# A change to a kernel

A Trainium2 kernel in raw Bass. Each change is traced through the code before it is run; then its result is given, and at the end why.

## The inputs

From the reference program:

~~~python
D_MODEL = 1024
BATCH = 1
SEQ = 1024
DEPTH = 1
DEC_BATCH = 8
DEC_SEQ = 4
PAST_LEN = 8192
PAGE_SIZE = 128
D_MIX = D_MODEL
D_CONV = D_MIX // 2
D_LRU = D_MIX - D_CONV
CONV_GROUPS = 8
LRU_HEADS = 8
LRU_HEAD_DIM = D_LRU // LRU_HEADS
CONV_WIDTH = 31
LRU_CONV_WIDTH = 4
LRU_C = 8.0
D_FF = 2816
D_PLE = 256
D_IN = 2 * D_CONV + 2 * D_LRU
EPS = 1e-6
FFN_RES_WEIGHT = 0.5
kernel_name = "hymba_conformer_rglru_macaron_step"
~~~

The reference program's inputs, by name, type and shape:

~~~text
x_prompt: float32 [1, 1024, 1024]
x_sample: float32 [8, 4, 1024]
cache_conv: float32 [1, 8, 30, 512]
state_lru_conv: float32 [1, 8, 3, 512]
state_lru_h: float32 [1, 8, 512]
p_prompt: float32 [1, 1, 1024, 256]
p_sample: float32 [1, 8, 4, 256]
ffn1_pre_g: float32 [1, 1024]
ffn1_post_g: float32 [1, 1024]
ffn1_w_gu: float32 [1, 1024, 5632]
ffn1_w_down: float32 [1, 2816, 1024]
mix_pre_g: float32 [1, 1024]
mix_post_g: float32 [1, 1024]
w_in: float32 [1, 1024, 2048]
conv_w: float32 [1, 31, 512]
conv_b: float32 [1, 512]
conv_norm_g: float32 [1, 512]
lru_conv_w: float32 [1, 4, 512]
lru_conv_b: float32 [1, 512]
lru_wa: float32 [1, 8, 64, 64]
lru_ba: float32 [1, 512]
lru_wx: float32 [1, 8, 64, 64]
lru_bx: float32 [1, 512]
lru_lambda: float32 [1, 512]
w_out: float32 [1, 1024, 1024]
ffn2_pre_g: float32 [1, 1024]
ffn2_post_g: float32 [1, 1024]
ffn2_w_gu: float32 [1, 1024, 5632]
ffn2_w_down: float32 [1, 2816, 1024]
ple_norm_g: float32 [1, 1024]
ple_w_gate: float32 [1, 1024, 1024]
ple_w_proj: float32 [1, 256, 1024]
ple_post_g: float32 [1, 1024]
~~~

## The kernel

This version passes the check below. Parts that the changes do not touch are left out, as marked.

~~~python
from contextlib import ExitStack
import concourse.bass as bass
from concourse import mybir
F32 = mybir.dt.float32
F32R = mybir.dt.float32r
ALU = mybir.AluOpType
ACT = mybir.ActivationFunctionType
P = 128
D = 1024
KT = D // P
FF = 2816
NJ = 4
# ... lines 13 to 17 left out
C = TOK // NC
# ... lines 19 to 27 left out
G = 2
NI = FF // P // G
# ... lines 30 to 34 left out
STEP = NC * (2 * G + KT)
# ... lines 36 to 44 left out
def out_tiles(c):
    return [2 * (n % 4) + t for n in OUT_UNITS[c] for t in range(2)]
PLE_SEQ = [(c, n) for c in range(NC) for n in OUT_UNITS[c]]
def ring_plan():
    at, n = {}, 0
    def put(*key):
        nonlocal n
        at[key if len(key) > 1 else key[0]] = n
        n += 1
    def put_ple(c, v, ts):
        for t in ts:
            put("ple", c, v % 4, t)
    for c in range(NC):
        for k in range(KT):
            put("xT", c, k)
        if c == 0:
            put("params")
        n += 4
    at["ffn", 0] = n - 4 * NC
    assert n == at["ffn", 0] + 4 * NC
    n = at["ffn", 0] + NI * STEP
    for c in range(NC):
        for t in range(4):
            put("vg", c, t)
    for u in (2, 3, 4, 5):
        for c in range(NC):
            for t in range(2):
                put("in", u, c, t)
    for c in range(NC):
        for t in range(2):
            put("in", 6, c, t)
    put("state")
    for c in range(NC):
        for t in range(2):
            put("in", 7, c, t)
    for c in range(NC):
        for m in out_tiles(c):
            put("wout", c, m)
    at["ffn", 1] = n
    n += NI * STEP
    for u in PLE_SEQ[:2]:
        put_ple(*u, (0, 1))
    for c in range(NC):
        for k in range(PT):
            put("pT", c, k)
# ... lines 90 to 99 stand in the diff
NORMS = ([("pre1", c, KT) for c in range(NC)]
         + [(n, c, KT) for c in range(NC) for n in ("post1", "pre2")]
         + [("conv", c, NJ) for c in range(NC)]
         + [(n, c, KT) for c in range(NC) for n in ("post2", "pre3")]
         + [(n, c, KT) for c in range(NC) for n in ("post3", "pre4")]
         + [("post4", c, KT) for c in range(NC)])
NORM = {(n, c): i for i, (n, c, _) in enumerate(NORMS)}
TILES = [t for _, _, t in NORMS]
BEHIND = [i for i, (n, _, _) in enumerate(NORMS) if not n.startswith("pre")]
# ... lines 109 to 116 stand in the diff
    at, n = {}, 0
    first = NORM["conv", 0]
    def norm(i):
        nonlocal n
        at["norm", i], at["spread", i] = n, n + 1
        n += 2
    for i in CHAIN[:first]:
        norm(i)
    for p, slots in enumerate(PAIR_SLOTS):
# ... lines 126 to 132 left out
    for i in CHAIN[first:]:
        norm(i)
    return at
RING, RING_N = ring_plan()
AUX = aux_plan()
WIDE0 = {"ffn1": 0, "mix": 2 * NI, "ffn2": 2 * NI + 16, "ple": 4 * NI + 16}
N_WIDE = WIDE0["ple"] + 8
def gate_at(f, i, c):
    if isinstance(i, int) and i == 0 and f == 0:
        return RING["ffn", f] + 4 * c - KT * (NC - 1 - c)
    if isinstance(i, int) and i == 0 and c == NC - 1:
        return RING["ffn", f] + (4 + KT) * c
    return RING["ffn", f] + 4 * c
def down_at(f, i, c):
    if isinstance(i, int) and i == 0 and f == 1 and c < NC - 1:
        return RING["ffn", f] + 4 * (NC - 1) + KT * c
    return RING["ffn", f] + 4 * NC + KT * c
EARLY = 5
def gate_tile(f, i, c, t):
    if isinstance(i, int) and (f, i, c) == (1, 0, 2):
        return RING["ffn", f] + 4 * 2 + KT + EARLY + t
    if isinstance(i, int) and i == NI - 1:
        return RING["ffn", f] + ((0, 1, 2, 3), (4, 13, 14, 15), (16, 25, 26, 27))[c][t]
    return gate_at(f, i, c) + t
def down_tile(f, i, c, m):
    if isinstance(i, int) and (f, i, c) == (1, 0, 1) and m >= EARLY:
        return RING["ffn", f] + 4 * 3 + KT + m
    if isinstance(i, int) and i == NI - 1:
        return RING["ffn", f] + (5, 17, 28)[c] + m
# ... lines 162 to 164 left out
def build(nc, a, out):
    ctx = ExitStack()
    with ctx:
# ... lines 168 to 287 left out
        psum_free = sem("psum_free")
# ... lines 289 to 291 left out
        wide_hi = sem("wide_hi")
# ... lines 293 to 391 left out
        def _(sp_eng):
# ... lines 393 to 417 left out
            def store(n):
                c, q = divmod(n, 3)
                w, r0 = min(P, C - P * q), C * c + P * q
                eng.wait_ge(psum_free, RING["yT", c, 2 * q + 1] + 1)
# ... lines 422 to 454 left out
            for g, name in enumerate(("lru_wa", "lru_wx")):
                w = a[name][0].rearrange("(j two) r n -> two r j n", two=2)
                for half in range(2):
                    eng.dma_start(gate_raw[64 * half:64 * half + 64, g, :, 64 * half:64 * half + 64],
                                  w[half]).then_inc(gate_in, 16)
# ... lines 460 to 501 left out
        def _(eng):
# ... lines 503 to 532 left out
            eng.wait_ge(psum_full, RING["ffn", 0] + NI * STEP)
# ... lines 534 to 536 left out
            eng.wait_ge(sq_done, SQ0[NORM["pre2", 2] + 1])
# ... lines 538 to 550 left out
        def _(eng):
            def bank(n, ncols=C):
                if n >= BANKS:
                    eng.wait_ge(psum_free, n - BANKS + 1)
                return ps[:, n % BANKS, 0:ncols]
# ... lines 556 to 564 left out
            def tile_product(dst, s, t, c, mid=None, xs=(x_hi, x_lo)):
                for k in range(KT):
                    wh, wl = wide(s, k, t)
                    mm = passes(dst, wh, wl, xs[0][:, k, cols(c)], xs[1][:, k, cols(c)],
                                k == 0, k == KT - 1)
                    if k == KT - 1:
                        mm.then_inc(psum_full, 1)
                    if mid:
                        mid(k)
# ... lines 574 to 583 left out
            def norm_sum(name, c):
                i = NORM[name, c]
                n = AUX["norm", i]
                eng.wait_ge(add_done, ADD0[i + 1])
                if n >= 2:
                    eng.wait_ge(aux_free, n - 1)
                for q in range(3):
                    t0 = min(P * q, C - P)
                    mm = eng.matmul(ps_aux[:, n % 2, q:q + 1], ssum[:, i % 2, t0:t0 + P],
                                    ones[:, 0:1], start=True, stop=True)
                mm.then_inc(aux_full, 1)
            def norm_spread(name, c):
                i = NORM[name, c]
                n = AUX["spread", i]
                eng.wait_ge(inv_done, POS[i] + 1)
                eng.wait_ge(aux_free, n - 1)
                for q in range(3):
                    w = min(P, C - P * q)
                    mm = eng.matmul(ps_aux[:, n % 2, P * q:P * q + w],
                                    std[:, 4 + q:5 + q].broadcast_to([P, P]), ident[:, P - w:P],
                                    start=True, stop=True)
                mm.then_inc(aux_full, 1)
            def down_products(f, i, c, ms=range(KT), mid=None):
                Q = NI * NC * G * f
                eng.wait_ge(a_lo_done, i * (NC * G) + (Q + 2 * c + 2))
                for m in ms:
                    off = down_tile(f, i, c, m)
                    bank_at(i * STEP, off)
                    dst = ps[:, off % BANKS, 0:C]
                    for t in range(G):
                        sl = slice(t * D + m * P, t * D + m * P + P)
                        mm = passes(dst, wd_hi[:, sl], wd_lo[:, sl], a_hi[:, t, cols(c)],
                                    a_lo[:, t, cols(c)], t == 0, t == G - 1)
                    mm.then_inc(psum_full, 1)
                    if mid:
                        mid(m)
            SPECS = [(0, 0), (0, 1), (1, 0), (1, 1)]
            def gate_products(f, i, c, mid=None, ts=range(4)):
                for t in ts:
                    s, h = SPECS[t]
                    if c == 0 and h == 0:
                        wide_ready(f, i, s)
                    off = gate_tile(f, i, c, t)
                    bank_at(i * STEP, off)
                    tile_product(ps[:, off % BANKS, 0:C], s, h, c, mid and (lambda k: mid(c, t, k)))
            def wide_ready(f, i, s):
                eng.wait_ge(wide_lo, i * 4 + (2 * WIDE0[f"ffn{f + 1}"] + 2 * (s + 1)))
            def down_ready(f, i):
                eng.wait_ge(down_lo, i + (NI * f + 1))
            def ffn_step(f, i):
                for c in range(NC):
                    gate_products(f, i, c)
                down_ready(f, i)
                for c in range(NC):
                    down_products(f, i, c)
            def ffn_first(f, x0, mid):
                for c in range(NC):
                    eng.wait_ge(x_lo_done, x0 + PAIRS * (c + 1))
                    gate_products(f, 0, c, mid=mid)
                    if c == 1:
                        down_ready(f, 0)
                        down_products(f, 0, 0)
                        down_products(f, 0, 1, range(EARLY))
                down_products(f, 0, 1, range(EARLY, KT))
                down_products(f, 0, 2)
            def ffn_last(f, post, pre):
                i = NI - 1
                def in_gates(c, t, k):
                    if (c, t, k) == (1, 1, 4):
# ... lines 653 to 665 stand in the diff
                down_products(f, i, 0)
# ... lines 667 to 675 stand in the diff
                    w = min(P, C - P * q)
                    mm = eng.transpose(dst[:, P * q:P * q + w],
                                       src(3 * c + q)[0:w, k * P:k * P + P], ident[0:w, 0:w])
                mm.then_inc(psum_full, 1)
            eng.wait_ge(const_ready, 4)
            for c in range(NC):
# ... lines 682 to 684 left out
                if c == 0:
                    eng.wait_ge(rows_in, 16 * (len(VECTORS) + 3))
                    dst = bank(RING["params"], 512)
# ... lines 688 to 696 left out
                norm_sum("pre1", c)
# ... lines 698 to 700 left out
                norm_spread("pre1", c)
                start_products(gate_at(0, 0, c) + 3, SPECS[3:], c)
            down_ready(0, 0)
            for c in range(NC):
                down_products(0, 0, c)
            with eng.Fori(1, NI - 1) as i:
                ffn_step(0, i)
            ffn_last(0, "post1", "pre2")
            def vg_group(c, ns, mid=None):
                dsts = [bank(RING["vg", c, n]) for n in ns]
                for k in range(KT):
# ... lines 712 to 719 left out
                    if mid:
                        mid(k)
            def second_norms(k):
                if k == 6:
                    norm_sum("pre2", 1)
                if k == 7:
                    norm_spread("pre2", 1)
# ... lines 727 to 736 stand in the diff
                if n == 2:
                    eng.wait_ge(wide_lo, 2 * (WIDE0["mix"] + 2))
                tile_product(bank(RING["vg", 0, n]), n // 2, n % 2, 0)
            vg_group(1, (0, 1, 2, 3), second_norms)
            vg_group(2, (0, 1))
            vg_group(2, (2, 3), third_norms)
            def lru_gates(x):
                j, c, t = lru_tile(x)
                for g, which in enumerate("ri"):
                    n = AUX[which, x]
                    eng.wait_ge(aux_free, n - 1)
# ... lines 748 to 758 stand in the diff
                j, s = divmod(t, CSLOT)
                n = AUX["conv", t]
                eng.wait_ge(aux_free, n - 1)
                if s == 0:
# ... lines 763 to 765 left out
                for cc in range(CG):
                    dst = ps_aux[:, n % 2, cc * NOUT:cc * NOUT + NOUT]
                    for back in range(2):
                        mm = eng.matmul(dst, toep(t)[:, cc, back, :],
# ... lines 770 to 776 stand in the diff
                if c == 0:
                    eng.wait_ge(wide_lo, 2 * (WIDE0["mix"] + u + 1))
                for t in range(2):
                    tile_product(bank(RING["in", u, c, t]), u % 2, t, c)
# ... lines 781 to 787 left out
            def gelu_hook(n):
                if n % 4 == 3:
                    norm_sum("conv", n // 4)
                if n % 4 == 0 and n:
                    norm_spread("conv", n // 4 - 1)
            in_unit(6, gelu_hook)
# ... lines 794 to 799 left out
            in_unit(7, lambda n: gelu_hook(n + 6))
            def out_unit(c, n):
                v = WIDE0["mix"] + 8 + n
# ... lines 803 to 806 left out
                for t in range(2):
                    at = 2 * OUT_UNITS[c].index(n) + t
                    tile_product(bank(RING["wout", c, 2 * (n % 4) + t]), v % 2, t, c,
                                 lambda k: out_norms(c, at, k), (y_hi, y_lo))
            def out_norms(c, at, k):
                if (c, at, k) == (0, 0, 7):
                    norm_spread("conv", 2)
                if (c, at, k) == (1, 0, 5):
                    norm_sum("post2", 0)
                if (c, at, k) == (1, 1, 4):
                    norm_spread("post2", 0)
                if (c, at, k) == (2, 0, 6):
                    norm_sum("post2", 1)
                if (c, at, k) == (2, 1, 5):
                    norm_spread("post2", 1)
                if (c, at, k) == (2, 3, 2):
                    norm_sum("pre3", 0)
                if (c, at, k) == (2, 4, 2):
                    norm_spread("pre3", 0)
# ... lines 826 to 828 left out
            def first_norms(c, t, k):
                if (c, t, k) == (1, 0, 0):
                    norm_sum("pre3", 1)
                if (c, t, k) == (1, 0, 5):
                    norm_spread("pre3", 1)
# ... lines 834 to 850 left out
            def ple_gates(c, n, mid=None):
# ... lines 852 to 855 left out
                for t in range(2):
                    tile_product(bank(RING["ple", c, n % 4, t]), v % 2, t, c,
                                 mid and (lambda k: mid(t, k)))
            def ple_proj(c, n):
                q = n % 4
                for t in range(2):
                    dst = bank(RING["ple", c, q, 2 + t])
# ... lines 863 to 867 left out
            def ple_unit(s, mid=None):
                ple_gates(*PLE_SEQ[s], mid)
                ple_proj(*PLE_SEQ[s])
            def to_tokens(c):
                for q in range(3):
                    w = min(P, C - P * q)
                    for half in range(2):
                        n = RING["yT", c, 2 * q + half]
                        eng.wait_ge(psum_free, n - BANKS + 1)
                        for k in range(4):
                            kk = 4 * half + k
                            eng.wait_ge(y_fin, PAIRS * c + kk // 2 + 1)
                            mm = eng.transpose(ps[0:w, n % BANKS, k * P:k * P + P],
                                               acc[:, kk, C * c + P * q:C * c + P * q + w],
                                               ident[:, :])
                        mm.then_inc(psum_full, 1)
# ... lines 884 to 890 left out
            ple_unit(2)
            ple_unit(3)
            def fifth(t, k):
                if (t, k) == (0, 3):
                    norm_sum("pre4", 1)
                if (t, k) == (1, 1):
                    norm_spread("pre4", 1)
                if (t, k) == (1, 7):
                    norm_sum("post3", 2)
            def ninth(t, k):
                if (t, k) == (0, 3):
                    norm_sum("pre4", 2)
                if (t, k) == (1, 1):
                    norm_spread("pre4", 2)
                if (t, k) == (1, 6):
                    norm_sum("post4", 0)
            ple_unit(4, fifth)
            ple_unit(5, lambda t, k: (t, k) == (0, 2) and norm_spread("post3", 2))
            ple_unit(6)
# ... lines 910 to 920 stand in the diff
            to_tokens(2)
        @block.scalar
        def _(eng):
# ... lines 924 to 928 left out
            def split_half(v, h, s=None, gain=None, last_use=None):
                if s is None:
                    s, gain = v % 2, wide_gain(v)
                if last_use is None and v >= 2:
                    last_use = wide_last_use(v - 2)
                if last_use is not None and h == 0:
                    eng.wait_ge(psum_full, last_use)
                eng.wait_ge(raw_in[h], v * 16 + 16)
                if gain is None:
                    sl = slice(h * HALF, (h + 1) * HALF)
                    eng.activation(w_hi[s][:, sl], raw[:, sl], ACT.Copy).then_inc(wide_hi, 1)
                    return
                for k in range(4 * h, 4 * h + 4):
                    sl = slice(k * WIDE, (k + 1) * WIDE)
                    ins = eng.activation(w_hi[s][:, sl], raw[:, sl], ACT.Copy, scale=vec(gain, k))
                ins.then_inc(wide_hi, 1)
            def split_wide(v):
                for h in range(2):
                    split_half(v, h)
            def split_down(d, last_use=None):
                if last_use is not None:
                    eng.wait_ge(psum_full, last_use)
                eng.wait_ge(rawd_in, d * 16 + 16)
                eng.activation(wd_hi[:, :], rawd[:, :], ACT.Copy).then_inc(down_hi, 1)
# ... lines 953 to 965 left out
            def root(name, c):
                i = NORM[name, c]
                n = AUX["norm", i]
                eng.wait_ge(aux_full, n + 1)
                if i > 0:
                    eng.wait_ge(inv_done, POS[i])
                eng.activation(std[:, 0:3], ps_aux[:, n % 2, 0:3], ACT.Sqrt,
                               scale=1.0 / (P * TILES[i]), bias=eps_t[:, :]).then_inc(aux_free, 1)
            def spread(name, c):
                i = NORM[name, c]
                n = AUX["spread", i]
                eng.wait_ge(aux_full, n + 1)
                eng.activation(rstd_tile(i), ps_aux[:, n % 2, 0:C], ACT.Copy).then_inc(aux_free, 1)
# ... lines 979 to 996 left out
            def hidden_hi(f, i, c, h):
                R, Q = RING["ffn", f], NI * NC * G * f
                eng.wait_ge(prod_done, NC * G * i + (Q + 2 * c + h + 1))
                if not isinstance(i, int) or i:
                    eng.wait_ge(psum_full, STEP * i + (R - STEP + 4 * NC + KT * (c + 1)))
# ... lines 1002 to 1020 left out
            def halves(f, i):
                def next_half(s, h):
                    V = WIDE0[f"ffn{f + 1}"]
                    if isinstance(i, int) and i == NI - 1:
                        split_half(V + 2 * NI + s, h)
                    else:
                        split_half(i * 2 + (V + 2 + s), h, s, f"ffn{f + 1}_pre_g",
                                   i * STEP + (gate_tile(f, i, 2, 1 + 2 * s) + 1))
                return next_half
            def down_hi_part(f, i):
                split_down(i + NI * f, None if isinstance(i, int) and i == 0
                           else i * STEP + RING["ffn", f])
# ... lines 1033 to 1039 left out
            def post_square(f, post, c, m):
                square(NORM[post, c], m, acc_tile(c, m)[:, 0, :], psum_free,
                       (NI - 1) * STEP + down_tile(f, NI - 1, c, m) + 1)
            def ffn_last(f, post, pre, x0):
                i = NI - 1
                half = halves(f, i)
                def pair(c, q):
                    apply_pair(pre, c, x0, acc_tile, q)
# ... lines 1048 to 1053 left out
                for m in range(KT):
                    post_square(f, post, 0, m)
                root(post, 0)
                if f == 0:
                    eng.wait_ge(taps_out, 16 * 2 * NJ)
                spread(post, 0)
                silu(f, i, 1, 1)
                pair(0, 0)
                hidden_hi(f, i, 1, 0)
                hidden_hi(f, i, 1, 1)
                pair(0, 1)
                silu(f, i, 2, 0)
# ... lines 1066 to 1082 stand in the diff
                    n, r0 = (P, C * c + P * q) if q < 2 else (C - 2 * P, C * c + 2 * P)
                    if c == 2 and q == 2:
                        n = LAST - 2 * P
                        eng.dma_start(x_in8[n:n + NB * DEC, 0, :],
# ... lines 1087 to 1091 left out
            for c in range(NC):
                for k in range(KT):
# ... lines 1094 to 1096 left out
                    square(NORM["pre1", c], k, ps[:, n % BANKS, 0:C])
                if c == 0:
                    eng.wait_ge(half_done, 1)
                    split_wide(0)
                    split_wide(1)
                root("pre1", c)
                spread("pre1", c)
# ... lines 1104 to 1110 left out
            for j in range(NJ):
                for half in range(2):
                    first = rev[:, j, 2 * BLK * half + BLK - 1:2 * BLK * half + BLK]
                    rows_of = bass.AP(tensor=first.tensor, offset=first.offset,
                                      ap=[first.ap[0], [-1, BLK], [1, BLK]])
                    eng.dma_start(toep_dram[P * j:P * j + P, half, :, :], rows_of
# ... lines 1117 to 1119 left out
            ffn_last(0, "post1", "pre2", 0)
# ... lines 1121 to 1129 left out
                eng.wait_ge(psum_free, ring_n + 1)
                eng.activation(glu[:, b, :], glu[:, b, :], ACT.Sigmoid).then_inc(sig_done, 1)
            def glu_batch(c):
                for t in range(2):
# ... lines 1134 to 1140 stand in the diff
            pre2_pair(1, 3)
            for m in range(KT):
                post_square(0, "post1", 2, m)
            root("pre2", 1)
            spread("pre2", 1)
            root("post1", 2)
            spread("post1", 2)
            pre2_pair(2, 0)
# ... lines 1149 to 1158 stand in the diff
            split_wide(WIDE0["mix"] + 3)
            def conv_evict(t):
                j, s = divmod(t, CSLOT)
                n = AUX["conv", t]
# ... lines 1163 to 1170 left out
            split_wide(WIDE0["mix"] + 4)
# ... lines 1172 to 1174 left out
            split_wide(WIDE0["mix"] + 5)
# ... lines 1176 to 1205 left out
            for p, slots in enumerate(PAIR_SLOTS):
# ... lines 1207 to 1210 left out
                if p == NC:
                    split_wide(WIDE0["mix"] + 6)
# ... lines 1213 to 1271 left out
                square(NORM["post2", c], at, oc_tile(c, m)[:, 0, :], psum_free,
                       RING["wout", c, m] + 1)
            def pre3_pair(c, q):
                apply_pair("pre3", c, 3 * PAIRS, oc_tile, q)
# ... lines 1276 to 1303 left out
            for at, m in enumerate(out_tiles(2)):
                oc_copy(2, m)
                if at == 0:
                    root("post2", 1)
                if at == 1:
                    split_wide(OUT0 + 6)
                    spread("post2", 1)
                if at == 2:
                    root("pre3", 0)
                    pre3_pair(1, 0)
                if at == 3:
                    split_wide(OUT0 + 7)
                    spread("pre3", 0)
                if at == 4:
                    pre3_pair(1, 1)
                if at == 5:
                    split_wide(WIDE0["ffn2"])
                    pre3_pair(1, 2)
            split_wide(WIDE0["ffn2"] + 1)
# ... lines 1323 to 1333 left out
            def hook(c, at):
                if (c, at) == (0, "g1"):
                    root("pre3", 1)
                    spread("pre3", 1)
                    down_hi_part(1, 0)
                if (c, at) == (0, "u0"):
                    root("post2", 2)
                if (c, at) == (0, "lo"):
                    spread("post2", 2)
                if (c, at) == (1, "u0"):
                    pre3_pair(2, 0)
                if (c, at) == (1, "lo"):
# ... lines 1346 to 1353 left out
                        first_down(1, m)
                    root("pre3", 2)
                    spread("pre3", 2)
            ffn_step(1, 0, hook)
# ... lines 1358 to 1366 stand in the diff
            def gate_unit(s):
                gates(s)
                next_split(s)
            def next_split(s):
# ... lines 1371 to 1379 stand in the diff
                for q in range(3):
                    w, n = min(P, C - P * q), 3 * c + q
                    if n >= 2:
                        eng.wait_ge(y_out[n % 2], 16 * (n // 2))
                    for half in range(2):
                        k = RING["yT", c, 2 * q + half]
                        eng.wait_ge(psum_full, k + 1)
                        if q + half == 0:
                            eng.wait_ge(psum_free, k)
                        eng.activation(y_stage[0:w, n % 2, 512 * half:512 * half + 512],
# ... lines 1390 to 1402 stand in the diff
            pre4_pair(1, 3)
            gate_unit(3)
            for m in range(KT):
                post_square(1, "post3", 2, m)
            root("pre4", 1)
            spread("pre4", 1)
            gates(4)
            root("post3", 2)
            next_split(4)
            spread("post3", 2)
            for q in range(4):
                pre4_pair(2, q)
                if q < 3:
                    gate_unit(5 + q)
# ... lines 1417 to 1433 stand in the diff
            stage_out(2)
        @block.vector
        def _(eng):
# ... lines 1437 to 1444 left out
            def bank(n):
                eng.wait_ge(psum_full, n + 1)
                return ps[:, n % BANKS, 0:C]
# ... lines 1448 to 1467 left out
            def split_half(v, h):
                for k in range(4 * h, 4 * h + 4):
                    split_tile(v, k)
            def split_wide(v):
                for h in range(2):
                    split_half(v, h)
            def split_down(d):
                eng.wait_ge(down_hi, d + 1)
                eng.tensor_tensor(wd_lo[:, :], rawd[:, :], f32(wd_hi[:, :]), ALU.subtract
                                  ).then_inc(down_lo, 1)
            def add_square(i, m):
                eng.wait_ge(sq_done, SQ0[i] + m + 1)
                if ADD0[i] + m - 1 > 0:
                    eng.wait_ge(add_done, ADD0[i] + m - 1)
                eng.tensor_tensor(ssum[:, i % 2, :], ssum[:, i % 2, :], sq[:, (ADD0[i] + m - 1) % SQ, :],
                                  ALU.add
                                  ).then_inc(add_done, 1)
            def add_squares(name, c):
                i = NORM[name, c]
                for m in range(1, TILES[i]):
                    add_square(i, m)
            def invert(name, c):
                i = NORM[name, c]
                eng.wait_ge(aux_free, AUX["norm", i] + 1)
                if i:
                    eng.wait_ge(aux_full, AUX["spread", CHAIN[POS[i] - 1]] + 1)
                eng.reciprocal(std[:, 4:7], std[:, 0:3]).then_inc(inv_done, 1)
            def rstd(name, c):
                i = NORM[name, c]
                eng.wait_ge(aux_free, AUX["spread", i] + 1)
                return rstd_tile(i)
            def apply_pair(post, c, x0, src, gain, pre, q, mid=None):
# ... lines 1500 to 1511 left out
                eng.tensor_tensor(two, two, f32(x_lo[:, m:m + 2, cols(c)]), ALU.add
                                  ).then_inc(x_new if pre else y_fin, 1)
# ... lines 1514 to 1578 left out
            def down(f, i, c, m):
                off = down_tile(f, i, c, m)
                src = bank_at(i * STEP, off)
                if isinstance(i, int) and i == 0:
                    eng.tensor_copy(acc[:, m, cols(c)], src).then_inc(psum_free, 1)
                    return
                before = down_at(f, None, c) + m - STEP
                eng.wait_ge(psum_free, STEP * i + (before + 1))
                eng.tensor_tensor(acc[:, m, cols(c)], src, acc[:, m, cols(c)], ALU.add
                                  ).then_inc(psum_free, 1)
            def ffn_step(f, i, hook=None):
                for c in range(NC):
                    hidden_chunk(f, i, c, tiles(f, i), hook and (lambda at: hook(c, at)))
                    if c == 0:
                        split_down(i + NI * f)
                down_sums(f, i)
            def down_sums(f, i):
                for c in range(NC):
                    for m in range(KT):
                        down(f, i, c, m)
# ... lines 1599 to 1607 left out
            def ffn_last(f, post, pre, x0):
                i = NI - 1
                def pair(c, q, mid=None):
                    apply_pair(post, c, x0, acc_tile, half_gain(f), pre, q, mid)
# ... lines 1612 to 1623 left out
                split_down(i + NI * f)
# ... lines 1625 to 1629 left out
                for m in range(KT):
                    down(f, i, 0, m)
                    if m > 1:
                        add_square(NORM[post, 0], m - 1)
                add_square(NORM[post, 0], KT - 1)
                take(1, 1)
                invert(post, 0)
                pair(0, 0)
                take(1, 2)
                pair(0, 1, last_up)
                low(1)
                take(2, 0)
                for m in range(KT):
                    down(f, i, 1, m)
                    if m == 2:
                        pair(0, 2)
# ... lines 1646 to 1664 stand in the diff
                        n = RING["pT", c, k]
                        eng.wait_ge(pt_hi, PT * c + k + 1)
                        eng.tensor_tensor(a_lo[:, k, cols(c)], ps[:, n % BANKS, 0:C],
                                          f32(a_hi[:, k, cols(c)]), ALU.subtract
                                          ).then_inc(psum_free, 1)
            def vectors():
# ... lines 1671 to 1680 left out
                for f in range(2):
                    g0 = ROW[f"ffn{f + 1}_post_g"]
# ... lines 1683 to 1707 left out
            for c in range(NC):
                i = NORM["pre1", c]
                for k in range(KT):
# ... lines 1711 to 1716 left out
                    if k:
                        add_square(i, k)
                if c == 0:
                    vectors()
                    split_wide(0)
                    split_wide(1)
                invert("pre1", c)
                hidden_chunk(0, 0, c, tiles(0, 0),
                             lambda at: (c, at) == (2, "g0") and split_down(0))
# ... lines 1726 to 1730 left out
            ffn_last(0, "post1", "pre2", 0)
# ... lines 1732 to 1746 left out
            def value(n, c, j):
                put_g(c, j, bank(n), rstd("pre2", c))
            def glu_gate(n, c, j):
                b = glu_n[0] % 2
                src = bank(n)
                if glu_n[0] >= 2:
                    eng.wait_ge(glu_done, glu_n[0] - 1)
                eng.tensor_tensor(glu[:, b, :], src, rstd("pre2", c), ALU.mult
# ... lines 1755 to 1775 left out
                    glu_mult(2 * c + j, c, j)
            def post1_pair(c, q):
                apply_pair("post1", c, 0, acc_tile, half_gain(0), "pre2", q)
            eng.wait_ge(psum_full, RING["vg", 0, 0] + 1)
# ... lines 1780 to 1786 stand in the diff
            post1_pair(1, 3)
            glu_mults(0)
            for m in range(1, KT):
                add_square(NORM["post1", 2], m)
                if m == 4:
                    invert("pre2", 1)
            values(1)
# ... lines 1794 to 1804 stand in the diff
            eng.wait_ge(psum_full, RING["ffn", 0] + NI * STEP)
            eng.memset(gate_raw[:, :, :, :], 0.0).then_inc(gate_zero, 1)
            def to_blocks(j):
                eng.wait_ge(glu_done, 6 * (j // 2 + 1))
# ... lines 1809 to 1831 left out
            split_wide(WIDE0["mix"] + 3)
# ... lines 1833 to 1837 left out
            split_wide(WIDE0["mix"] + 4)
# ... lines 1839 to 1843 left out
            split_wide(WIDE0["mix"] + 5)
            def lru_front(x):
# ... lines 1846 to 1856 left out
                src = bank(RING["in", 4 + x // 6, c, t])
                r = rstd("pre2", c)
# ... lines 1859 to 1959 left out
                eng.tensor_tensor(ge[:, n % 2, :], src, rstd("pre2", c), ALU.mult
                                  ).then_inc(psum_free, 1)
# ... lines 1962 to 2012 left out
            split_wide(WIDE0["mix"] + 9)
# ... lines 2014 to 2016 left out
            def out_pair(c, q):
                apply_pair("post2", c, 3 * PAIRS, oc_tile, mix_gain, "pre3", q)
            OUT0 = WIDE0["mix"] + 8
            split_wide(OUT0 + 2)
            split_wide(OUT0 + 3)
            add_squares("post2", 0)
            invert("post2", 0)
            out_pair(0, 0)
            split_wide(OUT0 + 4)
            out_pair(0, 1)
            split_wide(OUT0 + 5)
            out_pair(0, 2)
            out_pair(0, 3)
            add_squares("post2", 1)
            invert("post2", 1)
            split_wide(OUT0 + 6)
            out_pair(1, 0)
            invert("pre3", 0)
            split_wide(OUT0 + 7)
            out_pair(1, 1)
            split_wide(WIDE0["ffn2"])
            out_pair(1, 2)
            split_wide(WIDE0["ffn2"] + 1)
            def hook(c, at):
                if (c, at) == (0, "g0"):
                    out_pair(1, 3)
                if (c, at) == (0, "g1"):
                    for m in range(1, KT):
                        add_square(NORM["post2", 2], m)
                        if m == 4:
                            invert("pre3", 1)
                if (c, at) == (0, "u1"):
                    invert("post2", 2)
                if (c, at) == (0, "lo"):
                    split_down(NI)
# ... lines 2052 to 2055 left out
            eng.wait_ge(psum_free, RING["ffn", 1])
            for c in range(NC):
                if c == 2:
                    out_pair(2, 2)
                    out_pair(2, 3)
                    invert("pre3", 2)
                    eng.wait_ge(psum_free, gate_tile(1, 0, 2, 0))
                hidden_chunk(1, 0, c, tiles(1, 0), lambda at: hook(c, at))
            for m in range(EARLY, KT):
                down(1, 0, 1, m)
            for m in range(KT):
                down(1, 0, 2, m)
                tiles(1, 0)(1, m)
# ... lines 2069 to 2077 stand in the diff
            def gated(s):
                c, n = PLE_SEQ[s]
                for t in range(2):
                    src = bank(RING["ple", c, n % 4, 2 + t])
                    eng.wait_ge(gate_sig, 2 * s + t + 1)
                    z = acc[:, 2 * (n % 4) + t, cols(c)]
                    eng.tensor_tensor(z, src, z, ALU.mult).then_inc(psum_free, 1)
            def next_split(s):
                c, n = PLE_SEQ[s]
                if c == 2 and n < 6 or c < 2 and n not in OUT_UNITS[c + 1]:
                    split_wide(WIDE0["ple"] + n + 2)
            def ple_unit(s):
                gates(s)
                gated(s)
                next_split(s)
            def finish(c, q):
# ... lines 2094 to 2106 stand in the diff
            post3_pair(1, 2)
            ple_unit(2)
            post3_pair(1, 3)
            ple_unit(3)
            for m in range(1, KT):
# ... lines 2112 to 2142 stand in the diff
def lru_tile(x):
    u, r = divmod(x, 6)
    c, t = divmod(r, 2)
    return 2 * u + t, c, t
# ... lines 2147 to 2156 left out
def kernel(**inputs):
# ... lines 2158 to 2167 left out
    for i, (name, shape) in enumerate(_OUTS):
# ... lines 2169 to 2172 left out
~~~

## The check

Each version is built for the chip and then run in the instruction-level simulator with its race detector on. The run must end, and the outputs must be finite and agree with the reference within bounds. A version can fail by a data race, a semaphore race, a deadlock, NaN or inf, wrong values, a read of memory that it has not written, or a refusal by the build. The simulator fills memory that was never written with NaN and refuses most reads of bytes that still belong to an earlier tile. The race detector takes semaphore waits and drains, with what follows from them, as order. Queue order serves between TensorE's matmuls and transposes, except in the row-tile case below; on another engine it does not order a compute instruction's write after an earlier compute instruction's read, whatever the distance. It also counts as data races, when nothing orders them, two engines on one PSUM bank and 32-partition quadrant, reads included; two matmuls from different row tiles of one tiling mode into one bank and quadrant; and two Pool instructions in which different Q7 cores both read or both write the same 16 partitions, the cores being counted from each operand's start partition. A wait on an engine's compute instruction covers its earlier compute instructions. Most reads of SBUF or PSUM bytes last written under another tensor's name are refused, padding included.

## Change 1, to the kernel above

~~~diff
--- before.py
+++ after.py
@@ -90,10 +90,13 @@
     for u in PLE_SEQ[:2]:
         put_ple(*u, (2, 3))
     for c, v in PLE_SEQ[2:]:
-        put_ple(c, v, range(4))
-        if c == 2 and v >= 6:
-            for s in range(6):
-                put("yT", v - 6, s)
+        for t in range(4):
+            put_ple(c, v, (t,))
+            if (c, v, t) == (2, 7, 0):
+                for s in range(6):
+                    put("yT", 0, s)
+    for s in range(6):
+        put("yT", 1, s)
     for s in range(6):
         put("yT", 2, s)
     return at, n
@@ -109,8 +112,7 @@
 SQ0 = [sum(TILES[:i]) for i in range(len(TILES) + 1)]
 ADD0 = [sum(t - 1 for t in TILES[:i]) for i in range(len(TILES) + 1)]
 CHAIN = list(range(len(NORMS)))
-for _a, _b in (("pre2", "post1"), ("pre3", "post2"), ("pre4", "post3")):
-    CHAIN[NORM[_a, 0]], CHAIN[NORM[_b, 1]] = NORM[_b, 1], NORM[_a, 0]
+CHAIN[NORM["pre3", 0]], CHAIN[NORM["post2", 1]] = NORM["post2", 1], NORM["pre3", 0]
 POS = {i: n for n, i in enumerate(CHAIN)}
 PAIR_SLOTS = ((0, 1), (2, 3, 4), (5, 6, 7), (8, 9, 10), (11, 12, 13), (14, 15))
 def aux_plan():
@@ -653,13 +655,11 @@
                         norm_sum(post, 0)
                     if (c, t, k) == (1, 2, 1):
                         norm_spread(post, 0)
+                    if (c, t, k) == (2, 3, 4):
+                        norm_sum(pre, 0)
                 def in_downs(m):
-                    if m == 1:
+                    if m == 2:
                         norm_spread(post, 1)
-                    if m == 3:
-                        norm_sum(pre, 0)
-                    if m == 7:
-                        norm_spread(pre, 0)
                 gate_products(f, i, 0)
                 gate_products(f, i, 1, ts=(0,))
                 down_ready(f, i)
@@ -667,9 +667,11 @@
                 gate_products(f, i, 1, in_gates, (1, 2, 3))
                 gate_products(f, i, 2, ts=(0,))
                 down_products(f, i, 1)
-                gate_products(f, i, 2, ts=(1, 2, 3))
+                gate_products(f, i, 2, in_gates, (1, 2, 3))
+                norm_spread(pre, 0)
+                down_products(f, i, 2, (0,))
                 norm_sum(post, 1)
-                down_products(f, i, 2, mid=in_downs)
+                down_products(f, i, 2, range(1, KT), in_downs)
             def to_features(src, n, c, k):
                 dst = bank(n)
                 for q in range(3):
@@ -727,10 +729,8 @@
                     norm_sum("post1", 2)
                     norm_spread("post1", 2)
             def third_norms(k):
-                if k == 2:
+                if k == 4:
                     norm_sum("pre2", 2)
-                if k == 6:
-                    norm_spread("pre2", 2)
             eng.wait_ge(wide_lo, 2 * (WIDE0["mix"] + 1))
             eng.wait_ge(x_lo_done, PAIRS)
             for n in range(4):
@@ -748,11 +748,12 @@
                     passes(ps_aux[:, n % 2, 0:C], gw_hi[:, g, j, :], gw_lo[:, g, j, :],
                            xc_hi[:, x % 2, :], xc_lo[:, x % 2, :], True, True
                            ).then_inc(aux_full, 1)
-            def in_unit(u, behind=None):
+            def in_unit(u, behind=None, mid=None):
                 eng.wait_ge(wide_lo, 2 * (WIDE0["mix"] + u + 1))
                 for c in range(NC):
                     for t in range(2):
-                        tile_product(bank(RING["in", u, c, t]), u % 2, t, c)
+                        tile_product(bank(RING["in", u, c, t]), u % 2, t, c,
+                                     mid and (lambda k: mid(c, t, k)))
                         if behind:
                             behind(2 * c + t)
             def conv_slot(t):
@@ -770,7 +771,7 @@
                                         gt(j)[:, 1 - back:1 - back + NOUT, CG * s + cc],
                                         start=back == 0, stop=back == 1)
                 mm.then_inc(aux_full, 1)
-            in_unit(2)
+            in_unit(2, mid=lambda c, t, k: (c, t, k) == (0, 0, 1) and norm_spread("pre2", 2))
             in_unit(3)
             for p, slots in enumerate(PAIR_SLOTS):
                 u, c = 4 + p // NC, p % NC
@@ -910,11 +911,9 @@
             ple_unit(7)
             ple_unit(8, ninth)
             ple_unit(9, lambda t, k: (t, k) == (0, 3) and norm_spread("post4", 0))
-            norm_sum("post4", 1)
-            ple_unit(10)
-            to_tokens(0)
-            norm_spread("post4", 1)
-            ple_unit(11)
+            tenth = {(0, 2): norm_sum, (1, 2): norm_spread}
+            ple_unit(10, lambda t, k: (t, k) in tenth and tenth[t, k]("post4", 1))
+            ple_unit(11, lambda t, k: (t, k) == (0, 7) and to_tokens(0))
             norm_sum("post4", 2)
             norm_spread("post4", 2)
             to_tokens(1)
@@ -1066,17 +1065,21 @@
                 pair(0, 2)
                 half(0, 0)
                 pair(0, 3)
+                for m in range(3):
+                    post_square(f, post, 1, m)
                 silu(f, i, 2, 1)
-                for m in range(KT):
-                    post_square(f, post, 1, m)
-                root(post, 1)
+                root(pre, 0)
+                post_square(f, post, 1, 3)
                 hidden_hi(f, i, 2, 0)
                 hidden_hi(f, i, 2, 1)
+                for m in range(4, KT):
+                    post_square(f, post, 1, m)
+                spread(pre, 0)
+                half(0, 1)
+                root(post, 1)
                 spread(post, 1)
-                root(pre, 0)
-                half(0, 1)
-                spread(pre, 0)
                 half(1, 0)
+                pair(1, 0)
                 half(1, 1)
             for c in range(NC):
                 for q in range(3):
@@ -1134,7 +1137,6 @@
                     sigmoid_glu(2 * c + t, RING["vg", c, 2 + t])
             def pre2_pair(c, q):
                 apply_pair("pre2", c, 0, acc_tile, q)
-            pre2_pair(1, 0)
             pre2_pair(1, 1)
             glu_batch(0)
             pre2_pair(1, 2)
@@ -1149,10 +1151,9 @@
             glu_batch(1)
             for q in range(1, 4):
                 pre2_pair(2, q)
+            split_wide(WIDE0["mix"] + 2)
             root("pre2", 2)
-            split_half(WIDE0["mix"] + 2, 0)
             spread("pre2", 2)
-            split_half(WIDE0["mix"] + 2, 1)
             glu_batch(2)
             eng.wait_ge(gate_in, 64)
             eng.activation(gw_hi[:, :, :, :], gate_raw[:, :, :, :], ACT.Copy).then_inc(gw_hi_done, 1)
@@ -1358,9 +1359,9 @@
             with eng.Fori(1, NI - 1) as i:
                 ffn_step(1, i)
             ffn_last(1, "post3", "pre4", 6 * PAIRS)
-            def gates(s):
+            def gates(s, ts=(0, 1)):
                 c, n = PLE_SEQ[s]
-                for t in range(2):
+                for t in ts:
                     eng.wait_ge(psum_free, RING["ple", c, n % 4, t] + 1)
                     z = acc[:, 2 * (n % 4) + t, cols(c)]
                     eng.activation(z, z, ACT.Sigmoid).then_inc(gate_sig, 1)
@@ -1371,9 +1372,10 @@
                 c, n = PLE_SEQ[s]
                 if c == 2 and n < 6 or c < 2 and n not in OUT_UNITS[c + 1]:
                     split_wide(WIDE0["ple"] + n + 2)
-            def z_squares(c):
+            def z_squares(c, ms=range(KT)):
                 i = NORM["post4", c]
-                for b, m in enumerate(out_tiles(c)):
+                for b in ms:
+                    m = out_tiles(c)[b]
                     square(i, b, acc[:, m, cols(c)], psum_free,
                            RING["ple", c, m // 2, 2 + m % 2] + 1)
             def stage_out(c):
@@ -1390,13 +1392,12 @@
                                        ps[0:w, k % BANKS, :], ACT.Copy).then_inc(psum_free, 1)
             def pre4_pair(c, q):
                 apply_pair("pre4", c, 6 * PAIRS, acc_tile, q)
+            split_down(2 * NI, RING["ffn", 1] + NI * STEP)
             gates(0)
-            pre4_pair(1, 0)
+            pre4_pair(1, 1)
             next_split(0)
-            split_down(2 * NI, RING["ffn", 1] + NI * STEP)
             gates(1)
             p_to_features()
-            pre4_pair(1, 1)
             next_split(1)
             pre4_pair(1, 2)
             gate_unit(2)
@@ -1417,17 +1418,20 @@
             z_squares(0)
             root("pre4", 2)
             spread("pre4", 2)
-            gate_unit(8)
+            gates(8)
             root("post4", 0)
+            next_split(8)
             spread("post4", 0)
             z_squares(1)
             gate_unit(9)
             root("post4", 1)
+            spread("post4", 1)
             gate_unit(10)
+            z_squares(2, range(6))
+            gates(11, (0,))
             stage_out(0)
-            spread("post4", 1)
-            gate_unit(11)
-            z_squares(2)
+            gates(11, (1,))
+            z_squares(2, (6, 7))
             root("post4", 2)
             spread("post4", 2)
             stage_out(1)
@@ -1646,19 +1650,30 @@
                     if m == 5:
                         pair(0, 3)
                 take(2, 1)
-                add_squares(post, 1)
+                add_square(NORM[post, 1], 1)
+                add_square(NORM[post, 1], 2)
                 take(2, 2)
                 take(2, 3)
+                invert(pre, 0)
                 close(2)
+                add_square(NORM[post, 1], 3)
+                add_square(NORM[post, 1], 4)
                 low(2)
-                invert(post, 1)
+                for m in (5, 6, 7):
+                    add_square(NORM[post, 1], m)
                 for k in range(KT):
                     tiles(f, i)(0, k)
-                invert(pre, 0)
-                for m in range(KT):
+                    if k == 3:
+                        invert(post, 1)
+                for m in range(3):
+                    down(f, i, 2, m)
+                pair(1, 0)
+                for m in range(3, 6):
                     down(f, i, 2, m)
                 for k in range(KT):
                     tiles(f, i)(1, k)
+                for m in (6, 7):
+                    down(f, i, 2, m)
             def p_to_features():
                 for c in range(NC):
                     for k in range(PT):
@@ -1780,7 +1795,6 @@
             eng.memset(gsrc[0][:, SEQ:], 0.0)
             eng.memset(gsrc[1][:, SEQ:], 0.0)
             values(0)
-            post1_pair(1, 0)
             post1_pair(1, 1)
             glu_gates(0)
             post1_pair(1, 2)
@@ -1794,11 +1808,12 @@
             glu_gates(1)
             invert("post1", 2)
             post1_pair(2, 0)
+            post1_pair(2, 1)
             glu_mults(1)
-            for q in range(1, 4):
-                post1_pair(2, q)
+            post1_pair(2, 2)
+            post1_pair(2, 3)
+            split_wide(WIDE0["mix"] + 2)
             invert("pre2", 2)
-            split_wide(WIDE0["mix"] + 2)
             values(2)
             glu_gates(2)
             glu_mults(2)
@@ -2069,9 +2084,9 @@
             with eng.Fori(1, NI - 1) as i:
                 ffn_step(1, i)
             ffn_last(1, "post3", "pre4", 6 * PAIRS)
-            def gates(s):
+            def gates(s, ts=(0, 1)):
                 c, n = PLE_SEQ[s]
-                for t in range(2):
+                for t in ts:
                     src = bank(RING["ple", c, n % 4, t])
                     eng.tensor_tensor(acc[:, 2 * (n % 4) + t, cols(c)], src, rstd("pre4", c), ALU.mult
                                       ).then_inc(psum_free, 1)
@@ -2094,13 +2109,12 @@
                 apply_pair("post4", c, None, acc_tile, lambda m: vec("ple_post_g", m), None, q)
             def post3_pair(c, q):
                 apply_pair("post3", c, 6 * PAIRS, acc_tile, half_gain(1), "pre4", q)
+            split_down(2 * NI)
             gates(0)
-            post3_pair(1, 0)
+            post3_pair(1, 1)
             next_split(0)
-            split_down(2 * NI)
             gates(1)
             p_to_features()
-            post3_pair(1, 1)
             gated(0)
             gated(1)
             next_split(1)
@@ -2112,31 +2126,42 @@
                 add_square(NORM["post3", 2], m)
                 if m == 4:
                     invert("pre4", 1)
-            ple_unit(4)
+            gates(4)
+            gated(4)
             invert("post3", 2)
+            next_split(4)
             for q in range(4):
                 post3_pair(2, q)
                 if q < 3:
                     ple_unit(5 + q)
             add_squares("post4", 0)
             invert("pre4", 2)
-            ple_unit(8)
+            gates(8)
+            gated(8)
             invert("post4", 0)
+            next_split(8)
+            add_squares("post4", 1)
             finish(0, 0)
             finish(0, 1)
-            add_squares("post4", 1)
-            ple_unit(9)
+            gates(9)
+            gated(9)
             invert("post4", 1)
+            next_split(9)
             finish(0, 2)
             finish(0, 3)
             ple_unit(10)
-            eng.wait_ge(psum_free, RING["ple", 2, 3, 0])
             finish(1, 0)
+            gates(11, (0,))
+            for m in range(1, 6):
+                add_square(NORM["post4", 2], m)
             finish(1, 1)
-            ple_unit(11)
-            add_squares("post4", 2)
+            eng.wait_ge(psum_free, RING["ple", 2, 3, 1])
+            gates(11, (1,))
+            gated(11)
+            add_square(NORM["post4", 2], 6)
+            add_square(NORM["post4", 2], 7)
+            finish(1, 2)
             invert("post4", 2)
-            finish(1, 2)
             finish(1, 3)
             for q in range(4):
                 finish(2, q)
~~~

### Trace

1. Inventory.
- Ring plan: `yT 0` now sits after tile 0 of unit (2,7), `yT 1` after tile 3, then `yT 2`.
- CHAIN: only the pre3/post2 swap stays, so `pre2`/`pre4` chunk 0 precede `post1`/`post3` chunk 1 in `ps_aux`, `aux_full`, `aux_free`, `inv_done`.
- TensorE `ffn_last`: the `pre` sum moves into gate tile (2,3), and its spread goes before the downs of chunk 2.
- TensorE: `pre2` 2 sum moves to k=4, its spread into `in_unit(2)` through a new `mid`.
- TensorE tail: `post4` 1 norms inside unit 10; `to_tokens(0)` inside unit 11.
- ScalarE and VectorE: `ffn_last` reordered, `pair(1, 0)` moved into it; `mix+2` split, `split_down(2*NI)`, the glu region and the PLE tail reordered; `gates` takes `ts`, `z_squares` takes `ms`.

2. AUX numbering. With natural order, `post1` 0 has 6,7; `pre2` 0 has 8,9; `post1` 1 has 10,11; `pre2` 1 has 12,13. TensorE issues sum(post,0), spread(post,0), sum(pre,0) at (2,3,4), spread(pre,0), sum(post,1), spread(post,1) after m=2. That is 6 to 11 in order. ScalarE runs root/spread(pre,0), then root/spread(post,1), and VectorE inverts `pre` then `post`. `root(post,1)` waits `inv_done >= 5`, so `std[:, 0:3]` has been read; `invert(post,1)` waits `aux_full >= 10`, so `std[:, 4:7]` has been consumed by entry 9. The numbers agree.

3. Square and add order. `sq_done` and `add_done` count in NORMS order: 4 (`pre2` 0), 5 (`post1` 1), 6 (`pre2` 1). ScalarE runs pairs (0,0..3), then post squares m=0..7, then `pair(1,0)`. VectorE adds 1..7 of `post` 1 before `pair(1,0)`. The split loops cover range(3), 3, range(4,KT) and 1,2 / 3,4 / 5,6,7: each tile once.

4. Does the interleave in `ffn_last` close a cycle?
- `norm_sum(pre,0)` at (2,3,4) needs `pair(0,3)`. That needs ScalarE past `half(0,0)`, whose weight slot is free after gate tile (2,1), an earlier TensorE product.
- VectorE adds 1 and 2 need squares 0..2, issued before `silu(2,1)`. `take(2,1)` precedes the adds, so `silu(2,1)` is fed. `invert(pre,0)` needs `root(pre,0)`, right after that silu.
- Add 4 needs square 4, after `hidden_hi(f, i, 2, 1)`, which waits `prod_done` from the vector work before it, up to `close(2)`. That stands ahead of adds 3 and 4.
- `spread(pre,0)` needs TensorE's spread, which needs only the inversion. `half(0,1)` then feeds `tiles(0,4..7)`. `invert(post,1)` at k=3 needs `root(post,1)`, after `half(0,1)`; that half does not need vector tiles 4..7 of the same weights.
No cycle appears among the printed waits.

5. Downs of chunk 2. Offsets are 28+m in a step of 36; with BANKS taken as 6 (eight banks less two for `ps_aux`; its line is left out), m=0 waits offset 22 (down 1, m=5), m=3 waits 25 (gate tile), m=6 waits 28 (down 2, m=0), m=7 waits 29. VectorE frees 28,29,30 before `pair(1,0)`. That pair needs `spread(post,1)`, whose TensorE half follows m=2. Product m=2 needs offset 24 only. ScalarE reaches its `pair(1,0)` after `half(1,0)`, whose raw half needs `tiles(0,0..3)`, already done. `tiles(1,k)` needs `half(1,1)`, after the scalar pair, while the vector pair has been issued earlier. Downs 6,7 come last, still in ring order.

6. Can `pair(1,0)` overwrite operands in use? It changes x columns of chunk 1. TensorE's last gates on chunk 1 precede `norm_spread(post,1)` and its `aux_full`, which ScalarE waits on before releasing `aux_free` to VectorE. The remaining downs read `a_hi`/`a_lo`. The body of the vector `apply_pair` is partly left out, but the call has the same arguments as the removed `post1_pair(1, 0)` and `post3_pair(1, 0)`.

7. The `pre2` 2 move. `in_unit(2)` first waits `wide_lo` for `mix+2`. VectorE does that split before `invert("pre2", 2)`, and ScalarE before `root`. ScalarE's split needs the last use of `mix+0`, the product `vg(2,1)`, which precedes the sum at k=4 of `vg(2,(2,3))`. With vg starting at B, `in(2,0,0)` is B+12 and needs B+6, a tile of `glu_gates(1)`, freed before the split. The next, B+13, needs B+7. B+14 needs B+8, from `values(2)`, by which time the spread at (0,0,1) is issued. The order was moved on both engines.

8. Glu region. `post1_pair(2,1)` now precedes `glu_mults(1)`. ScalarE issues `glu_batch(1)` before its pair (2,1), and that batch needs only `glu_gates(1)`, already run. Neither that batch nor the pair (2,1) waits for `glu_mults(1)`.

9. PLE start. `split_down(2*NI, ...)` waits for the whole second FFN's products. All vector downs are before it, and TensorE's last, m=7, needs only down m=1. VectorE's own split waits `down_hi`, supplied before scalar `gates(0)`. Pair (1,1) follows gates(0) on both engines.

10. `post4` 0 and 1. ScalarE: gates(8), root 0, split, spread 0, `z_squares(1)`, unit 9, root 1, spread 1. VectorE: gated(8), invert 0, split, adds 1, finish(0,0..1), gated(9), invert 1, split 9. Spread 0 is in unit 9 at (0,3), whose weights came from an earlier split. Sum 1 in unit 10 needs weights from `next_split(8)`, done before the adds. ScalarE's `next_split(9)` precedes `root 1` and needs raw refilled after split 8, not vector split 9. No cycle.

11. Can the earlier `spread("post4", 1)` overwrite the rstd that finish(0,2..3) reads? `rstd_tile` is left out. The unchanged tail runs spread 2 while finish(1,3) may still read chunk 1's tile, so consecutive post norms must lie apart for that passing code to be ordered; chunks 0 and 1 are consecutive in BEHIND too. The older tenant, `post3` 2, was read before `invert("post4", 1)`, on which the spread depends.

12. The tail ring. Let T be tile 0 of unit 11; `yT 0` is T+1..T+6, tiles 1..3 are T+7..T+9, `yT 1` starts at T+10. `mid(7)` runs after the product's increment, so TensorE follows this order. `yT` s waits entry T-5+s; s=5 needs T, freed by vector `gates(11, (0,))`, which does not wait for ScalarE. `stage_out(0)` starts with `wait_ge(psum_free, T+1)`. VectorE resumes at `RING["ple", 2, 3, 1]` = T+7, after all six scalar increments. Scalar `gates(11, (1,))` waits T+8. `stage_out(1)` waits T+10. Two engines thus never increment `psum_free` unordered.

13. Are the token inputs final? `to_tokens(0)` waits `y_fin`, and finish(0,0..3) precede unit 10. `z_squares(2, range(6))` covers units 8..10, freed by then; (6,7) is after gates(11). Vector adds 1..5 stand after gates(11,(0,)), which needs only TensorE, so a full `sq` ring drains. `norm_sum("post4", 2)` needs adds 6,7, after gated(11). `finish(1,2)` before `invert` needs only chunk 1's rstd.

14. Weighing. Every traced wait has a producer ahead of it, and counts match the new order. The riskiest new access is `stage_out(0)` between the two gate tiles of unit 11, closed by `eng.wait_ge(psum_free, RING["ple", 2, 3, 1])`. Residual doubt lies in left-out bodies (`square`, `apply_pair`, the SP loads). The forecast is a pass.

Verdict before the run: it passes the check (chance of passing: 85 in 100).

### Result

The version passed the check. It also gave the right result on a Trainium2 chip.

## Why change 1 passed

A near version failed with a data race:

~~~text
RaceCondition: Single-core race (core 0)
WRITE(w_hi1_52) without proper synchronization with prior op READ(w_hi1_52) which is DVE instruction #852, but this WRITE is only synchronized with DVE instructions through #848.
Prior Instruction I-10286 : DVE TensorScalarPtr wait:S[wide_hi]>=47 out=[dt.float32r@w_lo1_54_set:[[2048, 128], [1, 256]]] in=[dt.float32@raw_55_set:[[2048, 128], [1, 256]], dt.float32@params_63_set+16:[[384, 128], [1, 1]], dt.float32@w_hi1_52_set:[[2048, 128], [1, 256]]] op0=AluOpType.mult reverse0=False op1=AluOpType.subtract reverse1=False apply_transpose=False is_tensor_scalar_addr=False is_scalar_tensor_tensor=True is_tensor_tensor_scan=False negate_second_output=False 
[cut]
~~~

From that version to this one:

~~~diff
--- before.py
+++ after.py
@@ -1081,6 +1081,4 @@
                 half(1, 0)
                 pair(1, 0)
-                half(1, 1)
-                half(1, 0)
                 half(1, 1)
             for c in range(NC):
~~~

In `ffn_last` ScalarE fills weight slot 1 by one `half(1, 0)` and one `half(1, 1)`, now with `pair(1, 0)` between them. `split_half` waits only for `last_use` on `psum_full` (when h is 0) and for `eng.wait_ge(raw_in[h], v * 16 + 16)`. Neither orders a second write of the same v after VectorE's subtraction for that v. The first write is safe because raw data for v should arrive only after VectorE has finished the previous raw contents, hence also its reads of v-2 in that slot. The load's own wait is on left-out lines, so that link is likely.

The near version repeated `half(1, 0)` and `half(1, 1)`. Both waits were already met. With NI = 11, v is 2*11+1 = 23, and its first half brings `wide_hi` to 2*23+1 = 47. That is the wait on the DVE reader in the message, which takes 256 columns of `w_hi1` and of raw. The writer is not named; likely it is the repeated `half(1, 0)`, ordered only through DVE #848 while the read is #852.

The race rule comes from the check and the message. The repeat would also raise `wide_hi` by two extra counts, loosening later waits; that effect was not reached. Issuing each half once keeps both the slot and the count right.

The trace in hindsight. The forecast was right. Steps 4 and 5 carried the part of `ffn_last` that matters: they follow `half(0, 1)`, `half(1, 0)`, `pair(1, 0)` and `half(1, 1)` against the vector tiles. They test for a cycle and for raw data, but do not ask what holds a write of `w_hi` behind VectorE's reads of it, which is the fault of the near version. Step 5 took BANKS as 6, step 11 inferred the layout behind `rstd_tile` from passing code, and step 6 relied on a partly left-out `apply_pair`; step 14 admits such bodies. The pass settles, for this simulator run, the doubts over rstd reuse, the tail's ring order and cycles. The separate chip run gave the right result.

To carry over. When moving weight splits between other ScalarE work, check that each half is issued once per v, and that its waits cover VectorE's last read of that slot: a `raw_in` threshold already met orders nothing for a repeat.
